# A change to a kernel

A Trainium2 kernel in raw Bass. Each change is traced through the code before it is run; then its result is given, and at the end why.

## The inputs

From the reference program:

~~~python
D_MODEL = 2048
BATCH = 1
SEQ = 256
DEPTH = 1
A_HEADS = 16
A_KV_HEADS = 4
A_HEAD_DIM = 64
A_GROUP = A_HEADS // A_KV_HEADS
WINDOW = 128
A_BLOCK = 128
A_Q_WIDTH = A_HEADS * A_HEAD_DIM
A_KV_WIDTH = A_KV_HEADS * A_HEAD_DIM
N_BUCKETS = 32
MAX_DISTANCE = 128
B_HEADS = 4
B_KEY_DIM = 128
B_VAL_DIM = 256
B_QK_WIDTH = B_HEADS * B_KEY_DIM
B_V_WIDTH = B_HEADS * B_VAL_DIM
B_GATE_RANK = 16
B_GATE_TAU = 16.0
B_CHUNK = 64
D_FF = -(-(8 * D_MODEL) // (3 * 256)) * 256
EPS = 1e-6
NEG_INF = -1e30
IN_SPLITS = (A_Q_WIDTH, A_KV_WIDTH, A_KV_WIDTH,
             B_QK_WIDTH, B_QK_WIDTH, B_V_WIDTH, B_GATE_RANK, B_V_WIDTH,
             D_MODEL, D_MODEL)
IN_WIDTH = sum(IN_SPLITS)
CHUNK = 64
Q_BLOCK = 128
ROPE_THETA = 500000.0
N_MEM = 256
MLA_HEADS = 8
MLA_NOPE = 128
MLA_ROPE = 64
MLA_V = 128
MLA_Q_LORA = 512
MLA_KV_LORA = 256
DSA_HEADS = 8
DSA_HEAD_DIM = 128
DSA_ROT = DSA_HEAD_DIM // 4
IDX_HEADS = 16
IDX_DIM = 64
IDX_ROT = IDX_DIM // 4
TOPK_MAX = 256
X_HEADS = 4
def setup_inputs(seed=0):
    out = dict(first_inputs(seed))
    for name, value in second_inputs(seed + 1).items():
        if name != "x":
            out[name + "_2"] = value
    return out
def setup_inputs(seed=0):
    import zlib
    import numpy as np
    out = dict(_drawn_inputs(seed))
    spreads = {}
    factors = {'sinks': 4.952,
     'gla_norm_g': 3.458,
     'g_cq_2': 8.0,
     'g_ckv_2': 8.0,
     'g_cross_2': 8.0,
     'g_mem_2': 8.0,
     'g_mlp_2': 9.563,
     'g_final_2': 7.934}
    for name, (base, spread) in spreads.items():
        noise = np.random.default_rng([zlib.crc32(name.encode()), seed]).standard_normal(out[name].shape)
        drawn = base * np.exp(spread * noise) if base else spread * noise
        out[name] = __import__('jax').numpy.asarray(drawn.astype(out[name].dtype))
    for name, factor in factors.items():
        out[name] = (out[name] * factor).astype(out[name].dtype)
    return out
~~~

## The kernel

This version passes the check below. Parts that the changes do not touch are left out, as marked.

~~~python
from contextlib import ExitStack
import numpy as np
import concourse.bass as bass
from concourse import mybir
F32 = mybir.dt.float32
F32R = mybir.dt.float32r
I32 = mybir.dt.int32
ALU = mybir.AluOpType
ACT = mybir.ActivationFunctionType
X = mybir.AxisListType.X
P = 128
SEQ, D = 256, 2048
NT = SEQ // P
DC = D // P
EPS = 1e-6
NEG = -1e30
RING = 4
LEAD = RING - 1
CK = 2
COLS = 512
# ... lines 21 to 24 left out
M_HEADS, M_NOPE, M_ROPE, M_VAL = 8, 128, 64, 128
# ... lines 26 to 30 left out
PI_BELOW = float(np.nextafter(np.float32(np.pi), np.float32(0)))
ROUND = 1.5 * 2.0 ** 23
C_HEADS, C_DIM = 4, 128
D_FF1, D_FF2 = 5632, 8192
# ... lines 35 to 40 stand in the diff
    plain = (0, 4, 5, 6, 7)
    for x in PLAN:
        if x == "S":
            s += 1
# ... lines 45 to 50 left out
PAIRS = pair_tiles()
SEVEN_AT = [i for i, x in enumerate(PAIRS) if x[2] == 0]
APART = [SEVEN_AT[q] + h for q in OWN_PLACE for h in range(2)]
# ... lines 54 to 77 left out
    half = M_ROPE // 2
# ... lines 79 to 83 left out
    seen = (dist >= 0) & (dist < 128)
# ... lines 85 to 90 left out
TRANSPOSES = {
# ... lines 92 to 125 left out
for name, src, i0 in (("glu6", "hb0", 20), ("glu5", "hb0", 0), ("relu5", "hb0", 16), ("relu6", "hb1", 20),
                      ("relu3", "hb0", 0), ("relu4", "hb1", 4)):
# ... lines 128 to 132 left out
    for kind, heads in (("A", A_HEADS), ("M", M_HEADS), ("S", S_HEADS), ("C", C_HEADS)):
# ... lines 134 to 140 left out
def attention_slots(kind):
    a, n = GROUP0[kind], NGROUPS[kind]
    slots = []
    for j in range(n + 2):
        slot = [("scores", a + j)] if j < n else []
# ... lines 146 to 153 left out
def make_block(w, k0, kc, c0, n, lhs, l0, evac, arg=0, needs=(), turn=0):
    return dict(w=w, k0=k0, kc=kc, c0=c0, n=n, lhs=lhs, l0=l0, evac=evac, arg=arg, needs=needs, norm=NORM_OF.get(w), ahead=0, turn=turn)
def tiles_in(b):
    return -(-b["kc"] // CK)
# ... lines 158 to 163 stand in the diff
    out, slots, n = [], list(slots), 0
    for s in dense:
        out.append(s)
        if s[0] == "tile":
            n += 1
            if n % every == 0 and slots:
                out += slots.pop(0)
    for s in slots:
        out += s
    return out
# ... lines 174 to 177 left out
def into_norm(n, blocks, turns):
    out = []
    for j, b in enumerate(blocks):
        if b is None:
            continue
        steps = [("tile", b, k) for k in range(tiles_in(b))] + [("evac", b, (0, 1))]
        out += after_tiles(steps, {k: both(f"u{i}") for (jj, k), i in turns.items() if jj == j}) + pieces_of_norm(n, j)
    return out
def out_of_norm(n, first, whole=None):
    tiles = [("tile", first, k) for k in range(whole or tiles_in(first))]
# ... lines 188 to 190 left out
def schedule():
    S = []
    w = lambda c0, n, evac, arg=0, needs=(): block_steps("w_in", 0, DC, c0, n, "xT", 0, evac, arg, needs)
    T = lambda j, t: ("T", f"x{j}", t)
    ssq = lambda n, j: [("ssq", n, j, t) for t in range(NT)]
    roots = lambda n: [("rstd", n, t) for t in range(NT)]
    first = w(0, 512, "qkva", 0, {0: "x0a", 1: "x0b", 2: "x1", 4: "x2", 6: "x3"})
    part = lambda k, t: ("part", first[0][1], k, t)
# ... lines 199 to 207 left out
    for c0, n, skip in ((0, 384, G_RANK), (384, 320, 0), (704, 320, 0)):
# ... lines 209 to 227 left out
    merged = tuple(f"merged{j}" for j in range(4))
    blocks = [make_block("w_out", 0, DC, 512 * j, 512, "xT", 0, "add", 512 * j, () if j else merged) for j in range(4)]
    sums_ = into_norm(2, blocks, {(3, 2): 0, (3, 4): 1, (3, 6): 2})
# ... lines 231 to 238 stand in the diff
    S += [("x_sums",)] + weave(up(0), [[], [("angles",)], [], [], [("x_split",)]], 1) + [("swiglu_up", 0, 6)]
    S += down("w_ffn_down", 0, 0, "glu6")
    S += [("swiglu_up", 5, 6), ("gain", 3), ("gain", 4)]
    blocks = [make_block("w_ffn_down", 24, 20, 512 * j, 512, "hT", 0, "add", 512 * j, () if j else hidden_needs("glu5", 5), 4)
              for j in range(4)]
    sums_ = into_norm(3, blocks, {(3, 2): 0, (3, 4): 1, (3, 6): 2})
# ... lines 245 to 276 left out
    steps = into_norm(5, [make_block("w_out_2", 8, 8, 512 * j, 512, "xT", 8, "add", 512 * j, () if j else ("s0", "s1"))
                          for j in range(4)], {(2, 1): 0, (2, 3): 1, (3, 2): 2})
# ... lines 279 to 293 left out
    S += [("T", "co1", 1), ("tile", o[0], 1), ("evac", o[0], (0, 1))] + pieces_of_norm(6, 0)
# ... lines 295 to 306 left out
    last = make_block("w_down_2", 48, 16, 1536, 512, "hT", 0, "add", 1536, (), 8)
# ... lines 308 to 312 left out
    return number(S)
def hidden_needs(name, n):
    return (None,) * (n - 1) + (name,)
# ... lines 316 to 323 stand in the diff
        at = dict(c, nth=seen.get(kind, 0))
        seen[kind] = at["nth"] + 1
        if kind in ("tile", "part"):
# ... lines 327 to 333 left out
            at["last"] = k == tiles_in(b) - 1
            c["lead"] += kind == "tile"
            if ts == (0,):
                at["tile"] += ahead
                ahead += 1
            else:
                ahead -= kind == "part"
                c["tile"] += 1
# ... lines 342 to 349 stand in the diff
            what = s[1]["evac"]
            at["root"] = wrote.get(("root", 1))
            for t in s[2]:
                wrote[what, s[1]["arg"], t] = c["block"]
# ... lines 354 to 364 left out
        elif kind in ("rstd", "c_root", "gla_root"):
# ... lines 366 to 372 left out
        elif kind in UNIT_STEPS:
# ... lines 374 to 389 left out
        elif kind in ("swiglu_up", "relu2_up"):
# ... lines 391 to 393 left out
            assert c["lead"] == c["tile"] + LEAD
            apart |= {c["tile"] + 16 * r + k for r in range(n) for k in APART}
            c["tile"] += 16 * n
            c["lead"] += 16 * n
            c["block"] += 2 * n
            c["unit"] += per * n
# ... lines 400 to 405 stand in the diff
            assert c["tile"] % RING == 0
        out.append((s, at))
    landed, seen = [], [0] * RING
# ... lines 409 to 417 stand in the diff
            return ctx.enter_context(nc.semaphore(name))
        base = (nc.sbuf_base + 63) // 64 * 64
        top = [base]
# ... lines 421 to 429 left out
        sums = put("sums", [P, 9, NT, 4])
# ... lines 431 to 433 left out
        w_hi = put("w_hi", [P, RING, CK, COLS], F32R)
        w_lo = put("w_lo", [P, RING, CK, COLS], F32R)
        xT = (put("xT_hi", [P, DC, SEQ], F32R), put("xT_lo", [P, DC, SEQ], F32R))
        X0 = top[0]
        x_sb = put("x_sb", [P, NT, D])
        ARENA = top[0]
        K = 1024
        def arena(name, shape, at, dt=F32):
            return put(name, shape, dt, at=ARENA + int(at * K))
# ... lines 443 to 450 left out
        SH = 52
        bias = arena("bias", [P, A_HEADS, SEQ], SH)
        still = arena("still", [P, COLS], SH, F32R)
# ... lines 454 to 456 left out
        p1 = arena("p1", [P, 2, 2, 258], SH + 40.25)
# ... lines 458 to 475 left out
        hT = (arena("hT_hi", [P, 24, SEQ], 0, F32R), arena("hT_lo", [P, 24, SEQ], 24, F32R))
        hb = arena("hb", [P, 2, NT, 512], 48)
        sil = arena("sil", [P, NT, 512], 56)
        s_raw = arena("s_raw", [P, 2, CK, COLS], 90)
        b_sum = arena("b_sum", [P, 4, COLS], 66)
        b_sum_hi = arena("b_sum_hi", [P, 4, COLS], 74, F32R)
# ... lines 482 to 487 stand in the diff
        gain = arena("gain", [P, D], 96)
        gain4 = arena("gain4", [P, D], 80)
        idx = arena("idx", [P, NT, 1104], 0)
        iqT = (arena("iqT_hi", [P, I_HEADS // 2, SEQ], 9, F32R), arena("iqT_lo", [P, I_HEADS // 2, SEQ], 17, F32R))
# ... lines 492 to 527 left out
        bank = [ctx.enter_context(nc.psum_tensor(f"unit{i}", [P, 512], F32)) for i in range(2)]
        psS = ctx.enter_context(nc.psum_tensor("psS", [P, 2, 256], F32))
        psO = ctx.enter_context(nc.psum_tensor("psO", [P, 2, 256], F32))
        keep_bias = nc.dram_tensor("keep_bias", [A_HEADS, C_BIASW], F32, kind="Internal")
        w_landed = [sem(f"w_landed{i}") for i in range(RING)]
        s_landed = [sem(f"s_landed{b}") for b in range(2)]
        hi_split = sem("hi_split")
        lo_split = sem("lo_split")
        tile_done = sem("tile_done")
# ... lines 537 to 560 left out
        squares = sem("squares")
        gained = sem("gained")
# ... lines 563 to 576 left out
        silu_done, relu_done, p1_copied = sem("silu_done"), sem("relu_done"), sem("p1_copied")
        x_summed, a_hi_split, a_lo_split = sem("x_summed"), sem("a_hi_split"), sem("a_lo_split")
        b_summed, b_hi_split = sem("b_summed"), sem("b_hi_split")
        b_lo_split, shared_read, seven_done = sem("b_lo_split"), sem("shared_read"), sem("seven_done")
# ... lines 581 to 591 left out
        def block_read(eng, b, t):
            eng.wait_ge(acc_free[b % 2][t], b // 2 + 1)
# ... lines 594 to 599 left out
        def units_read(eng, n):
            for i in range(2):
                if n >= i:
                    eng.wait_ge(unit_free[i], (n - i) // 2 + 1)
# ... lines 604 to 612 left out
        for s, at in SCHEDULE:
            if s[0] == "evac":
                BLOCK[s[1]["evac"], s[1]["arg"]] = at["block"]
        BUF = dict(qkva=qkva, gla=gla, glow=glow, idx=idx, c=c_sb, mq=mq, mkv=mkv, dsa=dsa, cqo=cqo)
# ... lines 617 to 668 left out
        def left(b, nth, t):
            what, arg, n, ac = b["evac"], b["arg"], b["n"], acc[nth % 2][t]
            to = BUF[what][:, t, arg:arg + n]
# ... lines 672 to 678 left out
        def outputs(kind, t, h, dv):
            to = {"A": qkva, "M": mout, "S": dsa, "C": cqo}[kind]
# ... lines 681 to 684 left out
        def loop_of(s):
            return s[0] == "swiglu_up", (s[2] if s[0] == "swiglu_up" else s[2] // 2) - 1
        def halves_of(pos):
            return [(q, h) for q, at_ in enumerate(SEVEN_AT) for h in range(2) if pos == at_ - 2 + h]
# ... lines 689 to 699 stand in the diff
            return (s_raw[:] if q in OWN_PLACE else w_raw[:, k:k + 2]).rearrange("p b c n -> p (b c) n")
        def whole(glu, b, t):
            return sil[:, t, :] if glu and b == 0 else hb[:, b, t, :]
        ident = cst[:, C_IDENT:C_IDENT + P]
        block = ctx.enter_context(nc.Block())
        @block.sync
        def _(sp):
            tok = lambda a: a.rearrange("(t p) d -> p t d", p=P)
            sp.dma_start(x_sb[:, 0, 0:256], t_in["x"][0, 0:P, 0:256]).then_inc(x0a_in[0], 16)
            def x_columns(a, b, landed):
                sp.dma_start(x_sb[:, :, a:b], tok(t_in["x"][0])[:, :, a:b]).then_inc(landed, 16)
            def tile(slot, free, src, kc, n):
                if free is not None:
                    sp.wait_ge(lo_split, free)
                sp.dma_start(w_raw[:, slot, 0:kc, 0:n], src.rearrange("(c p) n -> p c n", p=P)).then_inc(w_landed[slot], 16)
            for s, at in SCHEDULE:
                i = at["tile"]
                if s[0] == "tile" or s[0] == "part" and s[3] == 0:
# ... lines 718 to 721 left out
                    elif 2 <= i < 5:
                        x_columns(512 * (i - 1), 512 * i, x_in[i - 1])
                    r = (b["k0"] + k * CK) * P
                    tile(i % RING, i - RING + 1 if i >= RING else None,
# ... lines 726 to 731 stand in the diff
                        for k in FETCHES:
                            b, pair, _ = PAIRS[k]
                            row = slice(2 * pair * P, (2 * pair + 2) * P)
                            if glu:
# ... lines 736 to 738 left out
                            if k not in APART and k != 8:
                                sp.wait_ge(lo_split, i + k - RING + 1 + r * 16)
                            sp.dma_start(raw(k)[0], src.rearrange("(c p) n -> p c n", p=P)).then_inc(
# ... lines 742 to 747 left out
                elif s[0] == "store":
                    _, n, j, t = s
# ... lines 750 to 754 left out
        def _(pool):
            steps = [0]
            def after(ins):
                steps[0] += 1
                ins.then_inc(pool_step, 1)
                pool.wait_ge(pool_step, steps[0])
# ... lines 761 to 776 left out
            def rotate(which, t):
                v, half = heads_view(which, t)
# ... lines 779 to 785 left out
                for dst, a, b in zip(tmp, (x1, x2, x2, x1), (cos, sin, cos, sin)):
                    last = pool.tensor_tensor(dst, a, b, ALU.mult)
                after(last)
                pool.tensor_tensor(x1, tmp[0], tmp[1], ALU.subtract)
# ... lines 790 to 800 stand in the diff
                if s[0] == "ssq" and s[1:] == (1, 0, 0):
                    pool.wait_ge(tile_done, 3)
                    pool.dma_start(relb[0:32, :], t_in["rel_bias"]).then_inc(small_in, 16)
                    pool.dma_start(gup[0:G_RANK, :], t_in["w_gate_up"]).then_inc(small_in, 16)
                    pool.dma_start(gup[G_RANK:G_RANK + 1, :], t_in["b_gate"]).then_inc(small_in, 16)
                    rows(glag[:], t_in["gla_norm_g"][0], small_in)
                    rows(sinks_b[:], t_in["sinks"][0], small_in)
                    for t in range(NT):
                        pool.dma_start(pos_i[:, t:t + 1], t_in["positions_2"][0, t * P:(t + 1) * P].unsqueeze(1)).then_inc(small_in, 16)
# ... lines 810 to 823 left out
                elif s[0] == "gained":
                    _, n, j, t = s
# ... lines 826 to 882 left out
                elif s[0] == "evac" and s[1]["evac"] == "merge":
                    j = s[1]["arg"] // 512
                    for t in range(NT):
# ... lines 886 to 888 left out
                        pool.tensor_tensor(sigA[:, t, c], sigA[:, t, c], sigB[:, t, c], ALU.add).then_inc(
# ... lines 890 to 893 left out
                elif s[0] == "gain_mem":
                    j = s[1]
                    c = slice(512 * j, 512 * j + 512)
                    pool.wait_ge(mem_in[j], 16)
                    pool.wait_ge(gain_mem_in, 16)
                    for t in range(NT):
# ... lines 900 to 920 stand in the diff
                elif s[0] == "c_squares":
                    pool.wait_ge(x_normed, 8)
                    rows(gcq[:, 0:512], t_in["g_cq_2"][0], gcq_in)
                    rows(gcq[:, 512:768], t_in["g_ckv_2"][0], gcq_in)
# ... lines 925 to 929 left out
                elif s[0] == "rope":
                    which = s[1]
                    blocks = {"idx": [("idx", 368 * j) for j in range(3)], "kr": [("c", 416)],
# ... lines 933 to 939 left out
        def _(act):
            act.dma_start(cst[:, C_IDENT:C_IDENT + P], t_in["const"][:, C_IDENT:C_IDENT + P]).then_inc(ident_in, 16)
            act.dma_start(gain_rows[:], t_in["norm_mix_g"][0].rearrange("(c p) -> c p", p=P)).then_inc(gain_rows_in, 16)
            act.dma_start(x_sb[:, 1, 0:256], t_in["x"][0, P:2 * P, 0:256]).then_inc(x0a_in[1], 16)
            def split_hi(i, slot, uses, free, kc=CK, n=COLS):
                act.wait_ge(w_landed[slot], uses)
                if free is not None:
# ... lines 947 to 953 stand in the diff
            def hidden_hi(c, t, unit):
# ... lines 955 to 972 stand in the diff
                    act.wait_ge(rstd_ready, at["root"] + 1)
                    act.wait_ge(gained, at["gained"] + 1)
                    act.activation(u[:, t, c], u[:, t, c], ACT.Copy, scale=stat[:, 4 * n + t:4 * n + t + 1]).then_inc(
                        result_ready[0], 1)
                elif s[0] == "gain_T":
                    act.wait_ge(gain_turned, 1)
                    act.activation(gain_T[:], psO[:, 0, 0:DC], ACT.Copy).then_inc(gain_T_ready, 1)
                elif s[0] == "ssq":
                    _, n, j, t = s
# ... lines 982 to 997 left out
                elif s[0] == "T":
                    name, t = s[1], s[2]
                    _, _, w, n, dst, i0, mode = TRANSPOSES[name]
# ... lines 1001 to 1125 left out
                elif s[0] in ("swiglu_up", "relu2_up"):
                    glu, n = loop_of(s)
                    T, m0 = at["tile"], at["seven"]
# ... lines 1129 to 1134 left out
                    def activated(b, r):
                        for t in range(NT):
                            act.wait_ge(acc_free[(B + b) % 2][t], (B + b) // 2 + 1 + r)
                            v = whole(glu, b, t)
                            act.activation(v, v, ACT.Silu if glu else ACT.Relu, scale=over_rms(2 if glu else 6, t)).then_inc(
                                silu_done if glu else relu_done, 1)
                    def squared(b, r):
                        for t in range(NT):
                            v = hb[:, b, t, :]
                            act.wait_ge(relu_done, at["relus"] + 2 * b + t + 1 + r * 4)
                            act.activation(v, v, ACT.Square).then_inc(h2_ready, 1)
                    with act.Fori(0, n) as r:
                        for k in range(16):
                            for q, h in halves_of(k):
                                if h == 1:
                                    b_hi(q, h, r)
# ... lines 1151 to 1157 stand in the diff
                            if k == SEVEN_AT[-1] + 2:
                                act.wait_ge(seven_done, m0 + SEVENS + 1 + r * SEVENS)
                                if glu:
                                    act.wait_ge(acc_free[(B + 1) % 2][0], (B + 1) // 2 + r)
                                act.activation(whole(glu, 0, 0), psS[:].rearrange("p i k -> p (i k)"), ACT.Copy).then_inc(p1_copied, 1)
# ... lines 1163 to 1171 left out
        def _(pe):
            def products(ac, b_lhs, l0, kc, slot, n, t, start, stop):
                hi_, lo_ = b_lhs
# ... lines 1175 to 1179 left out
            def dense_tile(i, p, free, lhs, l0, kc, n, first, last, more=0, ts=(0, 1)):
                pe.wait_ge(lo_split, i + 1 + more)
                for t in ts:
                    if first and free is not None:
                        pe.wait_ge(acc_free[p][t], free)
                    ins = products(acc[p], lhs, l0, kc, i % RING, n, t, first, last)
                    if t == 0 and last:
# ... lines 1187 to 1195 stand in the diff
                def product(out_, left_, right, start=None):
                    for n, (l, k) in enumerate(((0, 0), (1, 0), (0, 1))):
                        ins = pe.matmul(out_, left_[l], right[k], start=bool(start) and n == 0, stop=start is not None and last and n == 2,
                                        skip_group_check=True)
                    return ins
                pe.wait_ge(lo_split, i + 1 + r * 16)
                product(acc[B % 2][0][:], x(0, 1), w(1, 0))
                if first:
                    pe.wait_ge(shared_read, m // SEVENS + 1 + r)
                product(flat(psS), x(0, 0), w(0, 0), first).then_inc(tile_done, 1)
                pe.wait_ge(lo_split, i + 2 + r * 16)
                product(acc[(B + 1) % 2][0][:], a(2), w(1, 1)).then_inc(tile_done, 1)
                pe.wait_ge(b_lo_split, 2 * m + 3 + r * (2 * SEVENS))
                product(flat(psO), a(0), s(0), first)
                pe.wait_ge(b_lo_split, 2 * m + 4 + r * (2 * SEVENS))
                product(acc[B % 2][1][:], x(1, 1), s(3))
                if first:
                    for t in range(NT):
                        pe.wait_ge(unit_free[t], units[0] + r * units[1])
                product(bank[0][:], a(3), s(1), first)
                product(bank[1][:], a(1), s(2), first).then_inc(seven_done, 1)
# ... lines 1217 to 1223 left out
            def source_ready(name, t, at):
                src, col, w, _, _, _, _ = TRANSPOSES[name]
# ... lines 1226 to 1286 left out
            LAST_T = {"A": "ak", "M": "mr", "S": "sk1", "C": "cqq"}
            for s, at in SCHEDULE:
                U, B = at["unit"], at["block"]
# ... lines 1290 to 1296 stand in the diff
                    if at["tile"] == 0:
                        t = s[3]
                        pe.wait_ge(hi_split, 1)
# ... lines 1300 to 1303 left out
                        pe.wait_ge(lo_split, 1)
# ... lines 1305 to 1322 left out
                elif s[0] == "T":
                    name, t = s[1], s[2]
                    _, _, w, n, _, _, _ = TRANSPOSES[name]
# ... lines 1326 to 1442 left out
                elif s[0] in ("swiglu_up", "relu2_up"):
                    glu, n = loop_of(s)
                    T, m0, h2 = at["tile"], at["seven"], at["hidden"]
                    assert U % 2 == 0
                    def hidden(b, t):
                        transpose_pieces(t, [hb[:, b, t, c * P:(c + 1) * P] for c in range(4)])
                    pe.wait_ge(a_lo_split, at["sums"])
                    with pe.Fori(0, n) as r:
                        for k, (b, pair, seven) in enumerate(PAIRS):
# ... lines 1452 to 1458 stand in the diff
                                for t in range(NT):
                                    pe.wait_ge(unit_free[t], U // 2 + k + r * 2)
                                    if k == 0:
                                        pe.wait_ge(shared_read, m0 // SEVENS + 1 + r)
                                    pe.wait_ge(h2_ready, h2 - 4 + 2 * k + t + 1 + r * 4)
                                    hidden(k, t)
                        if glu:
                            pe.wait_ge(shared_read, m0 // SEVENS + 2 + r)
                            for t in range(NT):
                                pe.wait_ge(acc_free[(B + 1) % 2][t], (B + 1) // 2 + r)
                                hidden(0, t)
        @block.vector
        def _(dve):
            steps = [0]
            def after(ins):
                steps[0] += 1
                ins.then_inc(dve_step, 1)
                dve.wait_ge(dve_step, steps[0])
            def lead(i):
                if i >= TILES:
# ... lines 1479 to 1484 stand in the diff
            def lo(name, bk, w, n, dst, i0, t):
                dve.tensor_tensor(dst[1][0:w, i0:i0 + n, t * P:(t + 1) * P], turned(name, bk, w, n),
                                  dst[0][0:w, i0:i0 + n, t * P:(t + 1) * P].bitcast(F32), ALU.subtract).then_inc(
                    unit_free[bk], 1)
            def hidden_lo(bk, c, t):
                dve.tensor_tensor(hT[1][:, bass.ds(c, 4), t * P:(t + 1) * P],
                                  bank[bk][:].rearrange("p (c q) -> p c q", q=P),
                                  hT[0][:, bass.ds(c, 4), t * P:(t + 1) * P].bitcast(F32), ALU.subtract).then_inc(
# ... lines 1493 to 1503 left out
            def loop_lead(T, pos, r):
                i, (src, c) = T + pos, raw(pos)
                dve.wait_ge(hi_split, i + 1 + r * 16)
                dve.tensor_tensor(w_lo[:, i % RING, c], src[:, c], w_hi[:, i % RING, c].bitcast(F32), ALU.subtract).then_inc(lo_split, 1)
            GLA_ROOT = [at["root"] for s, at in SCHEDULE if s[0] == "gla_root"]
            for s, at in SCHEDULE:
                U, B = at["unit"], at["block"]
                if s[0] == "lead" or s[0] == "tile":
                    lead(at["lead"])
                elif s[0] == "ssq":
                    _, n, j, t = s
# ... lines 1515 to 1587 left out
                elif s[0] == "evac":
# ... lines 1589 to 1629 left out
                    elif what == "add":
                        if arg == 0 and s[1]["w"] == "w_out":
                            dve.wait_ge(x_again_in, 16)
                        if arg == 0 and s[1]["w"] == "w_out_2" and s[1]["k0"] == 0:
                            dve.wait_ge(x_normed, 8)
                        for t in s[2]:
# ... lines 1636 to 1644 stand in the diff
                    sb_, _, _, scale, _ = attention(kind)
                    if kind == "A" and t == 0 and h % 8 == 0:
                        dve.wait_ge(bias_in[h // 4], 16)
                        dve.wait_ge(bias_in[h // 4 + 1], 16)
# ... lines 1649 to 1787 left out
                elif s[0] in ("swiglu_up", "relu2_up"):
                    glu, n = loop_of(s)
                    T, m0, S0, own = at["tile"], at["seven"], at["split"], steps[0]
# ... lines 1791 to 1794 left out
                    def b_sums(q, r):
                        B, m = seven_weights(q), 2 * (m0 + q)
                        dve.wait_ge(b_summed, m + 1 + r * (2 * SEVENS))
                        step(dve.tensor_tensor(b_sum[:, 2], b_sum[:, 1], B[:, 0], ALU.add), q + 1, r)
                        dve.tensor_tensor(b_sum[:, 3], B[:, 1], b_sum[:, 2], ALU.subtract).then_inc(b_summed, 1)
                    def b_lo(q, h, r):
                        dve.wait_ge(b_hi_split, 2 * (m0 + q) + h + 1 + r * (2 * SEVENS))
                        v = slice(2 * h, 2 * h + 2)
                        dve.tensor_tensor(b_sum_lo[:, v], b_sum[:, v], b_sum_hi[:, v].bitcast(F32), ALU.subtract).then_inc(b_lo_split, 1)
                    def shared_sums(r):
                        dve.wait_ge(p1_copied, m0 // SEVENS + 1 + r)
                        dve.wait_ge(seven_done, m0 + SEVENS + 1 + r * SEVENS)
                        second = whole(glu, 1, 1)
                        step(dve.tensor_tensor(second, whole(glu, 0, 0), bank[1][:], ALU.add), SEVENS + 1, r)
                        dve.tensor_tensor(whole(glu, 0, 1), second, bank[0][:], ALU.add)
                        p5 = psO[:].rearrange("p i k -> p (i k)")
                        step(dve.tensor_tensor(whole(glu, 1, 0), second, p5, ALU.add), SEVENS + 2, r)
                        dve.tensor_tensor(second, whole(glu, 0, 1), p5, ALU.add).then_inc(shared_read, 1)
                    def add_own(b, r):
                        if b == 0:
                            dve.wait_ge(shared_read, m0 // SEVENS + 2 + r)
                        for t in range(NT):
                            if t == 0:
                                dve.wait_ge(acc0_done, B + b + 1 + r * 2)
# ... lines 1819 to 1860 left out
    arrays, t_in = {}, {}
# ... lines 1862 to 1864 left out
        t_in[name] = nc.dram_tensor(f"in_{name}", a.shape, _mybir.dt.from_np(a.dtype), kind="ExternalInput").ap()
# ... lines 1866 to 1871 left out
~~~

## The check

Each version is built for the chip and then run in the instruction-level simulator with its race detector on. The run must end, and the outputs must be finite and agree with the reference within bounds. A version can fail by a data race, a semaphore race, a deadlock, NaN or inf, wrong values, a read of memory that it has not written, or a refusal by the build. The simulator fills memory that was never written with NaN and refuses most reads of bytes that still belong to an earlier tile.

## Change 1, to the kernel above

~~~diff
--- before.py
+++ after.py
@@ -35,6 +35,7 @@
 PLAN = "001S010S11S01"
 SEVENS = 3
 OWN_PLACE = (0, 2)
+DOWN_PLAN = "00101101S0101S1010S01"
 FETCHES = (0, 1, 2, 3, 4, 5, 8, 6, 7, 9, 10, 11, 12, 13, 14, 15)
 def pair_tiles():
     k, s, out = [0, 0], 0, []
@@ -158,6 +159,27 @@
 def block_steps(*args, **kw):
     b = make_block(*args, **kw)
     return [("tile", b, k) for k in range(tiles_in(b))] + [("evac", b, (0, 1))]
+def block_pair(w, k0, c0, needs, turn, turns=()):
+    b = [make_block(w, k0, 24, c0 + 512 * j, 512, "hT", 0, "add", c0 + 512 * j, needs, turn) for j in range(2)]
+    plain = [k for k in range(12) if not 1 <= k <= SEVENS]
+    k, q, out, tiles, turns = [0, 0], 0, [], 0, [()] + list(turns)
+    for i, x in enumerate(DOWN_PLAN):
+        if x == "S":
+            out.insert(-1, ("half", 0, q))
+            out.insert(-1, ("half", 1, q))
+            out.append(("seven", b[0], b[1], q))
+            q += 1
+            continue
+        j = int(x)
+        out.append(("tile", dict(b[1], ahead=1) if j and k[0] < len(plain) else b[j], plain[k[j]]))
+        k[j] += 1
+        out += turns.pop(0) if turns else ()
+        if k[j] == len(plain):
+            out += [("shared", c0, j), ("evac", b[j], (0, 1))]
+    return out
+def with_rest(c0, steps):
+    i = [n for n, s in enumerate(steps) if s[0] == "tile"][:2]
+    return steps[:i[0] + 1] + [("shared", c0, 2)] + steps[i[0] + 1:i[1] + 1] + [("shared", c0, 3)] + steps[i[1] + 1:]
 def both(name):
     return [("T", name, t) for t in range(NT)]
 def weave(dense, slots, every):
@@ -231,8 +253,10 @@
     S += sums_[:3] + both("merged3") + sums_[3:]
     def down(w, k0, turn, *last):
         needs = (None,) * (6 - len(last)) + last
-        blocks = [block_steps(w, k0, 24, 512 * j, 512, "hT", 0, "add", 512 * j, () if j else needs, turn) for j in range(4)]
-        return weave(blocks[0], [[]] + [both(x) for x in last], 1) + [s for b in blocks[1:] for s in b]
+        one = block_pair(w, k0, 0, needs, turn, [both(x) for x in last])
+        i = [n for n, s in enumerate(one) if s[0] == "half"][0]
+        one = [("h_sums", 2 + turn)] + one[:i] + [("h_split",)] + one[i:]
+        return one + with_rest(0, block_pair(w, k0, 1024, (), turn)) + [("shared", 1024, 2), ("shared", 1024, 3)]
     gate = lambda j, needs=(): ("w_ffn_gate", 0, DC, 512 * j, 512, "xT", 0, "silu", 0, needs)
     up = lambda j: block_steps("w_ffn_up", 0, DC, 512 * j, 512, "xT", 0, "glu", 0)
     S += out_of_norm(2, make_block(*gate(0, U_NEEDS)))
@@ -316,8 +340,8 @@
 UNIT_STEPS = ("T", "probs_T", "bias_row", "gate_z", "gate_sum", "gate_decay", "state", "gla_att",
               "gla_out", "idx")
 def number(steps):
-    out, shapes, wrote, seen, apart = [], {}, {}, {}, set()
-    c = dict(tile=0, lead=0, block=0, unit=0, split=0, hidden=0, seven=0, pairs=0, relus=0, silus=0, sums=0, squares=0, root=0, gained=0)
+    out, shapes, wrote, seen, apart, sevenths = [], {}, {}, {}, set(), {}
+    c = dict(tile=0, lead=0, block=0, unit=0, split=0, hidden=0, seven=0, places=0, pairs=0, relus=0, silus=0, sums=0, squares=0, root=0, gained=0)
     ahead = 0
     for s in steps:
         kind = s[0]
@@ -342,8 +366,16 @@
             shapes[at["tile"]] = (min(CK, b["kc"] - CK * k), b["n"])
         elif kind == "lead":
             c["lead"] += 1
-        elif kind == "x_split":
+        elif kind in ("x_split", "h_split"):
             c["sums"] += 1
+        elif kind == "seven":
+            for h in range(2):
+                sevenths[c["tile"]] = (h, c["places"])
+                apart.add(c["tile"])
+                c["tile"] += 1
+                c["lead"] += 1
+            c["seven"] += 1
+            c["places"] += 1
         elif kind == "x_sums":
             at["x_split"] = max(wrote[f"u{j}", 1] for j in range(2))
         elif kind == "evac":
@@ -400,6 +432,7 @@
             c["split"] += per * n
             c["hidden"] += 4 * n if per == 4 else 0
             c["seven"] += SEVENS * n
+            c["places"] += len(OWN_PLACE) * n
             c["pairs"] += n
             c["relus"] += 4 * n if per == 4 else 0
             c["silus"] += 2 * n if per == 2 else 0
@@ -409,9 +442,9 @@
     for i in range(c["tile"]):
         seen[i % RING] += i not in apart
         landed.append(seen[i % RING])
-    return out, c["tile"], wrote, shapes, landed
+    return out, c["tile"], wrote, shapes, landed, sevenths
 def build(nc, t_in, out):
-    SCHEDULE, TILES, LAST_UNIT, SHAPES, LANDED = schedule()
+    SCHEDULE, TILES, LAST_UNIT, SHAPES, LANDED, SEVENTHS = schedule()
     ctx = ExitStack()
     with ctx:
         def sem(name):
@@ -482,6 +515,10 @@
         b_sum_lo = arena("b_sum_lo", [P, 4, COLS], 82, F32R)
         a_sum_hi = arena("a_sum_hi", [P, 4, SEVENS, P], 98, F32R)
         a_sum_lo = arena("a_sum_lo", [P, 4, SEVENS, P], 60, F32R)
+        h_sum_hi = arena("h_sum_hi", [P, 4, SEVENS, P], 48, F32R)
+        h_sum_lo = arena("h_sum_lo", [P, 4, SEVENS, P], 54, F32R)
+        h_whole = arena("h_whole", [P, 2 * SEVENS, SEQ], 74)
+        h_sum = arena("h_sum", [P, 4, SEVENS, P], 82)
         x_whole = arena("x_whole", [P, 2 * SEVENS, SEQ], 0)
         a_sum = arena("a_sum", [P, 4, SEVENS, P], 8)
         u = arena("u", [P, NT, D], 64)
@@ -689,11 +726,11 @@
         def raw(pos):
             b, _, s = PAIRS[pos % 16]
             return (s_raw[:, b] if pos % 16 in APART else w_raw[:, pos % RING]), slice(1 if s == 1 else 0, CK)
-        def landing(T, m0, pos, r):
+        def landing(T, p0, pos, r):
             k = pos % 16
             if k in APART:
                 n = len(OWN_PLACE)
-                return s_landed[PAIRS[k][0]], 16 * (m0 // SEVENS * n + APART.index(k) // 2 + pos // 16 * n + 1) + r * (16 * n)
+                return s_landed[PAIRS[k][0]], 16 * (p0 + APART.index(k) // 2 + pos // 16 * n + 1) + r * (16 * n)
             return w_landed[k % RING], 16 * LANDED[T + pos] + r * (16 * IN_RING[k % RING])
         def seven_weights(q):
             k = SEVEN_AT[q] % RING
@@ -726,6 +763,14 @@
                          t_in[b["w"]][r:r + kc * P, b["c0"]:b["c0"] + b["n"]], kc, b["n"])
                     if i == 7:
                         sp.dma_start(cst[:, P:], t_in["const"][:, P:]).then_inc(const_in, 16)
+                elif s[0] == "seven":
+                    b, q = s[1], s[3]
+                    r = (b["k0"] + (q + 1) * CK) * P
+                    sp.wait_ge(lo_split, i - RING + 1)
+                    for h in range(2):
+                        c = s[1 + h]["c0"]
+                        sp.dma_start(s_raw[:, h], t_in[b["w"]][r:r + CK * P, c:c + 512].rearrange("(c p) n -> p c n", p=P)).then_inc(
+                            s_landed[h], 16)
                 elif s[0] in ("swiglu_up", "relu2_up"):
                     glu, n = loop_of(s)
                     with sp.Fori(0, n) as r:
@@ -790,11 +835,21 @@
                 last = pool.tensor_tensor(x2, tmp[2], tmp[3], ALU.add)
                 last.then_inc(roped[which], 1)
                 pool.wait_ge(roped[which], t + 1)
-            def b_sums(T, m0, q, r):
+            def input_sums(src, l0, total, to):
+                for j in range(0, 2 * SEVENS, 2):
+                    ins = pool.tensor_tensor(total[:, j:j + 2, :], src[0][:, l0 + j:l0 + j + 2, :].bitcast(F32),
+                                             src[1][:, l0 + j:l0 + j + 2, :].bitcast(F32), ALU.add)
+                after(ins)
+                v = total[:].rearrange("p (i c) (t q) -> p c t i q", c=2, q=P)
+                pool.tensor_tensor(to[:, 3], v[:, 0, 0], v[:, 0, 1], ALU.subtract)
+                after(pool.tensor_tensor(to[:, 0], v[:, 0, 1], v[:, 1, 1], ALU.add))
+                after(pool.tensor_tensor(to[:, 1], to[:, 0], v[:, 0, 0], ALU.subtract))
+                pool.tensor_tensor(to[:, 2], v[:, 1, 0], to[:, 1], ALU.subtract).then_inc(x_summed, 1)
+            def b_sums(T, m0, p0, q, r):
                 k, m = SEVEN_AT[q], 2 * (m0 + q)
                 B = seven_weights(q)
                 for pos in (k, k + 1):
-                    pool.wait_ge(*landing(T, m0, pos, r))
+                    pool.wait_ge(*landing(T, p0, pos, r))
                 pool.wait_ge(b_lo_split, m + 2 + r * (2 * SEVENS))
                 pool.tensor_tensor(b_sum[:, 0:2], B[:, 2:4], B[:, 0:4:2], ALU.subtract).then_inc(b_summed, 1)
             for s, at in SCHEDULE:
@@ -900,21 +955,24 @@
                         pool.tensor_tensor(mem_u[:, t, c], mem_sb[:, t, c], gain_mem[:, c], ALU.mult).then_inc(mem_gained, 1)
                 elif s[0] == "x_sums":
                     units_read(pool, at["x_split"])
-                    for j in range(0, 2 * SEVENS, 2):
-                        ins = pool.tensor_tensor(x_whole[:, j:j + 2, :], xT[0][:, j + CK:j + CK + 2, :].bitcast(F32),
-                                                 xT[1][:, j + CK:j + CK + 2, :].bitcast(F32), ALU.add)
-                    after(ins)
-                    v = x_whole[:].rearrange("p (i c) (t q) -> p c t i q", c=2, q=P)
-                    pool.tensor_tensor(a_sum[:, 3], v[:, 0, 0], v[:, 0, 1], ALU.subtract)
-                    after(pool.tensor_tensor(a_sum[:, 0], v[:, 0, 1], v[:, 1, 1], ALU.add))
-                    after(pool.tensor_tensor(a_sum[:, 1], a_sum[:, 0], v[:, 0, 0], ALU.subtract))
-                    pool.tensor_tensor(a_sum[:, 2], v[:, 1, 0], a_sum[:, 1], ALU.subtract).then_inc(x_summed, 1)
+                    input_sums(xT, CK, x_whole, a_sum)
+                elif s[0] == "h_sums":
+                    units_read(pool, at["unit"] - 1)
+                    pool.wait_ge(seven_done, at["seven"] + 1)
+                    input_sums(hT, s[1], h_whole, h_sum)
+                elif s[0] == "half" and s[1] == 0:
+                    m = 2 * at["seven"]
+                    for h in range(2):
+                        pool.wait_ge(s_landed[h], 16 * (at["places"] + 1))
+                    pool.wait_ge(b_lo_split, m + 2)
+                    B = s_raw[:].rearrange("p b c n -> p (b c) n")
+                    pool.tensor_tensor(b_sum[:, 0:2], B[:, 2:4], B[:, 0:4:2], ALU.subtract).then_inc(b_summed, 1)
                 elif s[0] in ("swiglu_up", "relu2_up"):
                     _, n = loop_of(s)
                     pool.wait_ge(unit_done, at["unit"])
                     with pool.Fori(0, n) as r:
                         for q in range(SEVENS):
-                            b_sums(at["tile"], at["seven"], q, r)
+                            b_sums(at["tile"], at["seven"], at["places"], q, r)
                 elif s[0] == "load_x":
                     pool.wait_ge(merged_ready, 8)
                     pool.dma_start(x_sb[:], t_in["x"][0].rearrange("(t p) d -> p t d", p=P)).then_inc(x_again_in, 16)
@@ -947,7 +1005,12 @@
                     act.wait_ge(tile_done, free)
                 act.activation(w_hi[:, slot, 0:kc, 0:n], w_raw[:, slot, 0:kc, 0:n], ACT.Copy).then_inc(hi_split, 1)
             def lead(i):
-                if i < TILES:
+                if i in SEVENTHS:
+                    h, place = SEVENTHS[i]
+                    act.wait_ge(s_landed[h], 16 * (place + 1))
+                    act.wait_ge(tile_done, i - RING + 1)
+                    act.activation(w_hi[:, i % RING, h:CK], s_raw[:, h, h:CK], ACT.Copy).then_inc(hi_split, 1)
+                elif i < TILES:
                     split_hi(i, i % RING, 16 * LANDED[i], i - RING + 1 if i >= RING else None, *SHAPES.get(i, (CK, COLS)))
             def hi(name, bk, w, n, dst, i0, t):
                 act.activation(dst[0][0:w, i0:i0 + n, t * P:(t + 1) * P], turned(name, bk, w, n), ACT.Copy).then_inc(unit_hi, 1)
@@ -955,18 +1018,28 @@
                 act.wait_ge(unit_done, unit)
                 act.activation(hT[0][:, bass.ds(c, 4), t * P:(t + 1) * P],
                                bank[t][:].rearrange("p (c q) -> p c q", q=P), ACT.Copy).then_inc(unit_hi, 1)
-            def loop_lead(T, m0, pos, r):
+            def loop_lead(T, p0, pos, r):
                 i, (src, c) = T + pos, raw(pos)
-                act.wait_ge(*landing(T, m0, pos, r))
+                act.wait_ge(*landing(T, p0, pos, r))
                 act.wait_ge(tile_done, i - RING + 1 + r * 16)
                 act.activation(w_hi[:, i % RING, c], src[:, c], ACT.Copy).then_inc(hi_split, 1)
             for s, at in SCHEDULE:
                 U, B = at["unit"], at["block"]
                 if s[0] == "lead" or s[0] == "tile":
                     lead(at["lead"])
-                elif s[0] == "x_split":
-                    act.wait_ge(x_summed, at["nth"] + 1)
-                    act.activation(a_sum_hi[:], a_sum[:], ACT.Copy).then_inc(a_hi_split, 1)
+                elif s[0] == "seven":
+                    lead(at["lead"])
+                    lead(at["lead"] + 1)
+                elif s[0] == "half":
+                    h, m = s[1], at["seven"]
+                    act.wait_ge(b_summed, 2 * m + h + 1)
+                    if h == 0:
+                        act.wait_ge(seven_done, m + 1)
+                    act.activation(b_sum_hi[:, 2 * h:2 * h + 2], b_sum[:, 2 * h:2 * h + 2], ACT.Copy).then_inc(b_hi_split, 1)
+                elif s[0] in ("x_split", "h_split"):
+                    to, src = (a_sum_hi, a_sum) if s[0] == "x_split" else (h_sum_hi, h_sum)
+                    act.wait_ge(x_summed, at["sums"] + 1)
+                    act.activation(to[:], src[:], ACT.Copy).then_inc(a_hi_split, 1)
                 elif s[0] == "scaled" and s[2] < 2:
                     _, n, j, t = s
                     c = slice(512 * j, 512 * j + 512)
@@ -1151,7 +1224,7 @@
                             if not glu and k in (1, 2):
                                 for t in range(NT):
                                     hidden_hi(r * 8 + 4 * (k - 1), t, U + 2 * (k - 1) + t + 1 + r * 4)
-                            loop_lead(T, m0, k + LEAD, r)
+                            loop_lead(T, at["places"], k + LEAD, r)
                             for q, h in halves_of(k):
                                 if h == 0:
                                     b_hi(q, h, r)
@@ -1187,9 +1260,9 @@
                         ins.then_inc(acc0_done, 1)
                 if 1 in ts:
                     ins.then_inc(tile_done, 1)
-            def seven_products(i, m, pair, B, units, first, last, r):
-                x = lambda t, c: [v[:, 2 * pair + c, t * P:(t + 1) * P] for v in xT]
-                a = lambda j: [v[:, j, pair - 1, :] for v in (a_sum_hi, a_sum_lo)]
+            def seven_products(i, m, lhs, l0, sums_, B, units, first, last, r):
+                x = lambda t, c: [v[:, l0 + c, t * P:(t + 1) * P] for v in lhs]
+                a = lambda j: [v[:, j] for v in sums_]
                 w = lambda c, b: [v[:, (i + b) % RING, c, :] for v in (w_hi, w_lo)]
                 s = lambda j: [v[:, j, :] for v in (b_sum_hi, b_sum_lo)]
                 flat = lambda v: v[:].rearrange("p i k -> p (i k)")
@@ -1290,7 +1363,12 @@
                 if s[0] in UNIT_STEPS:
                     bank_free(U)
                     ps = bank[U % 2]
-                if s[0] in ("tile", "part"):
+                if s[0] == "seven":
+                    q, turn = s[3], s[1]["turn"]
+                    pe.wait_ge(a_lo_split, at["sums"])
+                    seven_products(at["tile"], at["seven"], hT, turn + CK * (q + 1), [v[:, :, q] for v in (h_sum_hi, h_sum_lo)], B,
+                                   (U // 2, 0), q == 0, q == SEVENS - 1, 0)
+                elif s[0] in ("tile", "part"):
                     b, k = s[1], s[2]
                     if at["need"] is not None:
                         units_read(pe, at["need"])
@@ -1452,7 +1530,8 @@
                             p, free = (B + b) % 2, (B + b) // 2 + r
                             if seven == 0:
                                 q = SEVEN_AT.index(k)
-                                seven_products(T + k, m0 + q, pair, B, (U // 2, 1) if glu else (U // 2 + 2, 2), q == 0, q == SEVENS - 1, r)
+                                seven_products(T + k, m0 + q, xT, CK * pair, [v[:, :, pair - 1] for v in (a_sum_hi, a_sum_lo)], B,
+                                               (U // 2, 1) if glu else (U // 2 + 2, 2), q == 0, q == SEVENS - 1, r)
                             elif seven is None:
                                 dense_tile(T + k, p, free, xT, CK * pair, CK, 512, k == FIRST_AT[b], k == LAST_AT[b], r * 16)
                             if not glu and k < 2:
@@ -1479,6 +1558,11 @@
                     return
                 dve.wait_ge(hi_split, i + 1)
                 slot = i % RING
+                if i in SEVENTHS:
+                    h, _ = SEVENTHS[i]
+                    dve.tensor_tensor(w_lo[:, slot, h:CK], s_raw[:, h, h:CK], w_hi[:, slot, h:CK].bitcast(F32), ALU.subtract).then_inc(
+                        lo_split, 1)
+                    return
                 kc, n = SHAPES.get(i, (CK, COLS))
                 dve.tensor_tensor(w_lo[:, slot, 0:kc, 0:n], w_raw[:, slot, 0:kc, 0:n],
                                   w_hi[:, slot, 0:kc, 0:n].bitcast(F32), ALU.subtract).then_inc(lo_split, 1)
@@ -1636,9 +1720,40 @@
                             acc_ready(dve, b, t, last)
                             v = x_sb[:, t, arg:arg + 512]
                             dve.tensor_tensor(v, v, ac[t][:], ALU.add).then_inc(acc_free[b % 2][t], 1)
-                elif s[0] == "x_split":
-                    dve.wait_ge(a_hi_split, at["nth"] + 1)
-                    dve.tensor_tensor(a_sum_lo[:], a_sum[:], a_sum_hi[:].bitcast(F32), ALU.subtract).then_inc(a_lo_split, 1)
+                elif s[0] == "seven":
+                    lead(at["lead"])
+                    lead(at["lead"] + 1)
+                elif s[0] == "half":
+                    h, m = s[1], at["seven"]
+                    v = slice(2 * h, 2 * h + 2)
+                    if h == 0:
+                        B = s_raw[:].rearrange("p b c n -> p (b c) n")
+                        dve.wait_ge(b_summed, 2 * m + 1)
+                        after(dve.tensor_tensor(b_sum[:, 2], b_sum[:, 1], B[:, 0], ALU.add))
+                        dve.tensor_tensor(b_sum[:, 3], B[:, 1], b_sum[:, 2], ALU.subtract).then_inc(b_summed, 1)
+                    dve.wait_ge(b_hi_split, 2 * m + h + 1)
+                    dve.tensor_tensor(b_sum_lo[:, v], b_sum[:, v], b_sum_hi[:, v].bitcast(F32), ALU.subtract).then_inc(b_lo_split, 1)
+                elif s[0] == "shared":
+                    _, c0, part = s
+                    x_ = lambda b, t: x_sb[:, t, c0 + 512 * b:c0 + 512 * b + 512]
+                    p1, p5 = (v[:].rearrange("p i k -> p (i k)") for v in (psS, psO))
+                    p6, p7 = bank[0][:], bank[1][:]
+                    if part == 0:
+                        dve.wait_ge(seven_done, at["seven"] + 1)
+                    else:
+                        for t in range(NT):
+                            block_read(dve, at["block"] - 1, t)
+                    for b, t, src in (((0, 0, p1), (0, 1, p1), (1, 0, p1), (1, 1, p1)), ((0, 1, p7), (1, 0, p7), (1, 1, p7)),
+                                      ((0, 1, p6), (1, 0, p5), (1, 1, p6)), ((1, 1, p5),))[part]:
+                        ins = dve.tensor_tensor(x_(b, t), x_(b, t), src, ALU.add)
+                    if part == 3:
+                        ins.then_inc(shared_read, 1)
+                    else:
+                        after(ins)
+                elif s[0] in ("x_split", "h_split"):
+                    to, src, hi_ = (a_sum_lo, a_sum, a_sum_hi) if s[0] == "x_split" else (h_sum_lo, h_sum, h_sum_hi)
+                    dve.wait_ge(a_hi_split, at["sums"] + 1)
+                    dve.tensor_tensor(to[:], src[:], hi_[:].bitcast(F32), ALU.subtract).then_inc(a_lo_split, 1)
                 elif s[0] == "scores":
                     g = s[1]
                     kind, t, h, nk = GROUPS[g]
~~~

### Trace

1. The hunks, in order.
- `DOWN_PLAN`; `block_pair` and `with_rest` build steps `half`, `seven`, `shared`. `down` becomes two pairs, with `h_sums` and `h_split`.
- `number`: counters `sums`, `places`, `seven`; `sevenths`, `apart`.
- New arenas: `h_sum_hi` 48, `h_sum_lo` 54, `h_whole` 74, `h_sum` 82.
- `landing` takes `p0`; SP loads `s_raw` for `seven`.
- Pool: `input_sums`, `h_sums`, `half` (`x_summed`, `b_summed`).
- ACT: leads from `s_raw`, `half`, `h_split`.
- PE: `seven_products` takes its operands as arguments.
- DVE: lows, `half`, `shared` (`shared_read`, `x_sb`), `h_split`.

2. Plan counts. `plain` is [0,4..11], 9 tiles. "00101101S0101S1010S01" has 4+2+2+1 = 9 zeros and 9 ones, with three S. Tiles per pair are 18+6 = 24, as for two 12-tile blocks, so `c["tile"] % RING == 0` still holds. `seven` raises `tile` and `lead` by 2 each, which keeps the LEAD assert. Tile 0 is first in each block and tile 11 last, after every S, so the accumulator starts before the sevens and is read after them. Block 0's evac follows its ninth tile. The only later tile is the last "1", when `k[0]` is 9, so it drops `ahead`. `B` is constant for all three sevens.

3. Arithmetic. `s_raw` flattened is B0,B1 (block 0), B2,B3 (block 1). `b_sum[:, 0:2]` is B2-B0 and B3-B2; then B3-B2+B0 and B1 minus that. This matches the loop's `b_sums`. The loop gives (0,1)=p1+p7+p6, (1,0)=p1+p7+p5, (1,1)=p1+p7+p6+p5. Parts 0 to 3 of `shared` add p1 everywhere, then p7 to three, p6/p5/p6, then p5 to (1,1): equal. Rows `(k0+(q+1)*CK)*P` and columns `turn+CK*(q+1)` meet; `h_sums` starts at `2+turn`. For turn 8 the columns are 10..15, with no wrap.

4. Does `s_raw` get overwritten early? Let a seven hold tiles i', i'+1. The next starts at i = i'+6, since four tiles lie between. SP waits `lo_split` i-3 = i'+3, the low split of tile i'+2. DVE issues that at step i'-1, after both `half` steps, because leads run three ahead. By then DVE has read B0 and B1, and Pool's read came before `b_summed`. A following loop has T = i'+4; its place-3 fetch comes after place 2's wait on T-1 = i'+3. The same bound holds.

5. Counts on the sevens. `s_landed[h]` gets 16 per seven, and a loop gets two places per trip, which `places` follows with `len(OWN_PLACE) * n`. First S of a pair with `places`=p: Pool and ACT wait 16(p+1). `b_summed` goes 2m+1 (Pool), 2m+2 (DVE); ACT waits 2m+h+1. PE waits `b_lo_split` 2m+3 and 2m+4, the base of two that the loop also uses. Pool waits 2m+2 before rewriting `b_sum`, so each increment follows the preceding wait.

6. Could it deadlock? ACT at `seven` leads i'+3 and i'+4, the latter needing `tile_done` i'+1: the first tile of that seven on PE. PE needs `lo_split` i'+1 from an older step, and for `first` also `shared_read`. In pair two, part 3 stands after the second tile, ahead of the first seven. Its inputs are earlier PE products. `half` 0 on ACT waits for Pool's `b_summed` and for the previous seven. No cycle appears.

7. Are the aliased arenas safe? `h_whole` takes 6*256*4 = 6 KiB at 74..80, under `b_sum_hi` 74..82; `h_sum` 82..88 is under `b_sum_lo`. Pool waits `seven_done` at `seven`+1, the last product using both. ACT's later write of `b_sum_hi` follows `x_summed`, hence Pool's reads; DVE's write of `b_sum_lo` follows both its own read of `h_sum` and ACT's. `a_sum_hi` (98..104) and `a_sum_lo` (60..66) survive for the second loop. `s_raw` 90..98 meets `gain` 96..104, but the printed `gain` steps follow the next loop. The gain steps of the second feed-forward are left out.

8. `h_sum_hi` at 48..54 covers `hb[0]` and half of `hb[1]`. Are these still to be read? `glu6`, or the two relu transposes, come after tiles two and three. ACT's copies for them wait for the PE units, and `h_split` comes later on ACT, before tile eight. DVE writes `h_sum_lo` after `a_hi_split`. The next `swiglu_up` transposes `hb[0]` again at its first trip, now with `h_sum_hi` in it. The `T` name `glu5` with `i0` 0 and turn 4 puts the last block in column 0, so that first transposition is overwritten. The bytes are finite, and PE saw them ordered through `a_lo_split`. The suspicion closes as harmless.

9. New input order: the second dense tile is now k=4, ahead of the transposes. For relu its columns are 8,9, or 16,17 for turn 8. In the last trip the first seven waits `unit_free` at `U // 2 + 2 + 2r`, covering both hidden groups. For glu columns 8,9 date from trip 2, and trips 3 and 4 waited. Columns 16..19 are reached after the `T` steps. The sevens themselves wait through `h_sums`, whose `units_read` takes every unit up to `unit`-1.

10. PSUM: `psS`, `psO` and both unit banks hold the pair's sums until the shared parts. The first seven waits `unit_free` at U//2 and `shared_read`; no transposes fall between it and part 3. The following relu loop waits `shared_read` before its transposes, and the glu loop's come later still. The Trainium skill makes it a collision when two engines access one bank and quadrant at the same time; DVE reads these banks only after `seven_done`, while PE works in `acc`.

11. `x_sb` on DVE: the Trainium skill says the DRAIN after each DVE op does not make a same-engine read-after-write safe. Parts 0 to 2 end in `after(ins)`; later parts call `block_read` on `block`-1, which is b0 for part 1 and b1 for parts 2 and 3. Targets within one part are distinct. Part 3 increments `shared_read`, waited for by the next pair's or loop's work.

12. Legality: Pool touches SBUF only. Matmul operands are F32R written by ACT or DVE as F32R. Seven tile h=1 splits only c=1, and only `w(1, 1)` is read.

13. No fault survives. The riskiest new access is `h_sum_hi` over `hb`, closed by ACT's order behind the transposes' `unit_done` and by `pe.wait_ge(a_lo_split, at["sums"])`. The forecast is a pass, with residual doubt over the left-out gain steps and numbering lines.

Verdict before the run: it passes the check (chance of passing: 82 in 100).

### Result

The version deadlocked.

~~~text
DeadlockException: Deadlock detected!
simulate(): machine quiescent with 7 timeline(s) still parked — deadlock:
  Core 0: ACT waits for DVE, DVE waits for ACT.
  The program has branches, so an instruction said to be still to come may never run.
  Core 0: ACT is stuck at I-4279 (Activation, kernel.py:1212): acc00_free (Sem110) is 23 and must be >= 24. DVE I-19825 (TensorTensor, kernel.py:1937) would add 1, but comes 9 instructions after I-22396, where DVE is stuck; 30 more instructions would add to it.
  Core 0: DVE is stuck at I-22396 (FusedRegOps, just before kernel.py:1923): p1_copied (Sem182) is 6 and must be >= 8. ACT I-4268 (Activation, kernel.py:1235) adds 1 on each pass of its loop, and ACT is stuck in that loop at I-4279; 3 more instructions would add to it.
  Core 0: PL is stuck at I-2238 (RegisterAlu, just before kernel.py:854): w_landed1 (Sem101) is 1344 and must be >= 1360. SP I-814 (DMACopy, kernel.py:786) adds 16 on each pass of its loop, and SP is stuck in that loop at I-841; 92 more instructions would add to it.
  Core 0: SP is stuck at I-841 (DMACopy, kernel.py:786): lo_split (Sem107) is 370 and must be >= 371. DVE I-19696 (TensorTensor, kernel.py:1591) adds 1 on each pass of its loop, and DVE is stuck in that loop at I-22396; 416 more instructions would add to it.
  Core 0: PE is stuck at I-11531 (EventSemaphore, just before kernel.py:1295): shared_read (Sem189) is 8 and must be >= 9. DVE I-19816 (TensorTensor, kernel.py:1927) would add 1, but comes 6 instructions after I-22396, where DVE is stuck; 7 more instructions would add to it.
~~~

## Trying a fix

DVE is stuck just before line 1923: `p1_copied` is 6 and must be 8. Its wait in `shared_sums` is `m0 // SEVENS + 1 + r`. The first loop of five trips makes five copies and raises `seven` to 15; the two pairs of `down`, by `c["seven"] += 1` at their six sevens, raise it to 21 but copy nothing. Trip 0 of the next loop thus asks for 7 + 1 = 8, while ACT has added its sixth. ACT then waits for `acc00_free` 24, which DVE adds nine instructions later; PE (`shared_read` 9), SP (`lo_split` 371) and Pool wait behind. A repair can count loop trips only, as `at["pairs"]` does. The `shared_read` waits keep `m0 // SEVENS`, since part 3 of `shared` increments once per pair of blocks.

~~~diff
--- before.py
+++ after.py
@@ -1918,5 +1918,5 @@
                         dve.tensor_tensor(b_sum_lo[:, v], b_sum[:, v], b_sum_hi[:, v].bitcast(F32), ALU.subtract).then_inc(b_lo_split, 1)
                     def shared_sums(r):
-                        dve.wait_ge(p1_copied, m0 // SEVENS + 1 + r)
+                        dve.wait_ge(p1_copied, at["pairs"] + 1 + r)
                         dve.wait_ge(seven_done, m0 + SEVENS + 1 + r * SEVENS)
                         second = whole(glu, 1, 1)
~~~

At the stuck loop `pairs` is 5, so trip 0 asks for 6, exactly what ACT has added, and later loops keep step because `pairs` grows by `n`. The other printed counts include the sevens of `down` on both sides: `seven_done`, `b_lo_split`, `b_hi_split`, `b_summed` and `shared_read`. The risk is a left-out line that changes `pairs`, or a race or wrong value in the second feed-forward, which the deadlock hid. Chance of passing: 77 in 100.

The patched version passed the check.

The pass confirms that the `p1_copied` target was the one fault the check met; the races and wrong values that the forecast feared did not show. The patch cures: it adds no order beyond the one copy that each trip needs, and gives up no part of the change. Left-out lines show nothing against it in this run. The patched version was not run on a chip.

## Why change 1 failed

The deciding rule comes from the code: a wait can be met only if its target is no more than what the increments that can come before it add up to, and this target rose with sevens that add nothing to `p1_copied`. Before the change `seven` grew by `SEVENS * n` alone, so `m0 // SEVENS` equalled the loop trips, and each trip made one copy of `psS`. The new `shared` step reads `psS` directly and makes none.

A chip would hang too (not run): the wait cannot be met, which the Trainium skill's page on debugging hangs lists as a cause.

The trace in hindsight. The deciding line was visited by no step. Step 5 checked `s_landed`, `b_summed` and `b_lo_split` on the sevens, and step 6 closed with "No cycle appears" after looking only inside the `down` pairs. It was assumed that every consumer of `seven` wants the new total. That holds for `seven_done`, `b_lo_split` and `shared_read`, which the new steps advance too, but not for `p1_copied`.

Listing each use of `m0` in the loop branches, and for each the lines that raise the awaited semaphore, would have shown that only ACT's loop copy raises this one. The change gave `landing` its own `places` counter for the same kind of mismatch, which pointed at this.

Step 13's "No fault survives" falls with this. The plan counts of step 2 and the spacing of the sevens in step 4 hold.

To carry over. When a change adds a second source to a schedule counter, list every wait computed from that counter, also in unchanged lines, and check that the awaited semaphore is raised to match by the new source; where it is not, compute the target from a count of what does raise that semaphore, or raise it to match in the new source.
